# A change to a kernel

A Trainium2 kernel in raw Bass. Each change is traced through the code before it is run; then its result is given, and at the end why.

## The inputs

From the reference program:

~~~python
D_MODEL = 1024
BATCH = 1
SEQ = 256
DEPTH = 2
N_EVEN = (DEPTH + 1) // 2
N_ODD = DEPTH // 2
NORM_EPS = 1e-5
SSD_HEADS = 16
SSD_HEAD_DIM = 64
SSD_INNER = SSD_HEADS * SSD_HEAD_DIM
SSD_GROUPS = 2
SSD_STATE = 128
SSD_CONV = 4
SSD_CHUNK = 128
SSD_CONV_DIM = SSD_INNER + 2 * SSD_GROUPS * SSD_STATE
DT_MIN = 1e-3
DT_MAX = 1e-1
MOBA_HEADS = 8
MOBA_HEAD_DIM = 128
MOBA_INNER = MOBA_HEADS * MOBA_HEAD_DIM
MOBA_BLOCK = 256
MOBA_TOPK = 3
MOBA_QCHUNK = 32
Z_END = SSD_INNER
XBC_END = Z_END + SSD_CONV_DIM
DT_END = XBC_END + SSD_HEADS
Q_END = DT_END + MOBA_INNER
K_END = Q_END + MOBA_INNER
V_END = K_END + MOBA_INNER
EVEN_IN = V_END + MOBA_INNER
EVEN_MIX = SSD_INNER + MOBA_INNER
DIL_HEADS = 16
DIL_HEAD_DIM = 128
DIL_INNER = DIL_HEADS * DIL_HEAD_DIM
DIL_PATTERNS = ((128, 1), (512, 4), (2048, 16))
DIL_QBLOCK = 128
ODD_IN = 4 * DIL_INNER
kernel_name = 'hybrid_ssd_moba_dilated'
_drawn_inputs = setup_inputs
def setup_inputs(seed: int = 0) -> dict:
    key = jax.random.key(seed)
    ks = jax.random.split(key, 16)
    f32 = jnp.float32
    def nrm(k, shape, scale):
        return jax.random.normal(k, shape, f32) * scale
    x = nrm(ks[0], (BATCH, SEQ, D_MODEL), 1.0)
    even_norm = 1.0 + nrm(ks[1], (N_EVEN, D_MODEL), 0.02)
    even_w_in = nrm(ks[2], (N_EVEN, D_MODEL, EVEN_IN), D_MODEL ** -0.5)
    ssd_conv_w = nrm(ks[3], (N_EVEN, SSD_CONV, SSD_CONV_DIM), SSD_CONV ** -0.5)
    ssd_conv_b = nrm(ks[4], (N_EVEN, SSD_CONV_DIM), 0.02)
    dt0 = jnp.exp(jax.random.uniform(ks[5], (N_EVEN, SSD_HEADS), f32, math.log(DT_MIN), math.log(DT_MAX)))
    ssd_dt_bias = dt0 + jnp.log(-jnp.expm1(-dt0))
    ssd_a_log = jnp.log(jax.random.uniform(ks[6], (N_EVEN, SSD_HEADS), f32, 1.0, 16.0))
    ssd_d = 1.0 + nrm(ks[7], (N_EVEN, SSD_HEADS), 0.02)
    ssd_norm = 1.0 + nrm(ks[8], (N_EVEN, SSD_INNER), 0.02)
    even_w_out = nrm(ks[9], (N_EVEN, EVEN_MIX, D_MODEL), EVEN_MIX ** -0.5)
    odd_norm = 1.0 + nrm(ks[10], (N_ODD, D_MODEL), 0.02)
    odd_w_in = nrm(ks[11], (N_ODD, D_MODEL, ODD_IN), D_MODEL ** -0.5)
    odd_w_out = nrm(ks[12], (N_ODD, DIL_INNER, D_MODEL), DIL_INNER ** -0.5)
    final_norm = 1.0 + nrm(ks[13], (D_MODEL,), 0.02)
    return {'x': x, 'even_norm': even_norm, 'even_w_in': even_w_in, 'ssd_conv_w': ssd_conv_w,
            'ssd_conv_b': ssd_conv_b, 'ssd_dt_bias': ssd_dt_bias, 'ssd_a_log': ssd_a_log,
            'ssd_d': ssd_d, 'ssd_norm': ssd_norm, 'even_w_out': even_w_out,
            'odd_norm': odd_norm, 'odd_w_in': odd_w_in, 'odd_w_out': odd_w_out,
            'final_norm': final_norm}
def setup_inputs(seed=0):
    import zlib
    import numpy as np
    out = dict(_drawn_inputs(seed))
    spreads = {}
    factors = {'even_norm': 2.849,
     'ssd_conv_b': 3.601,
     'ssd_d': 24.595,
     'ssd_norm': 5.301,
     'odd_norm': 8.0,
     'final_norm': 7.501}
    for name, (base, spread) in spreads.items():
        noise = np.random.default_rng([zlib.crc32(name.encode()), seed]).standard_normal(out[name].shape)
        drawn = base * np.exp(spread * noise) if base else spread * noise
        out[name] = jnp.asarray(drawn.astype(out[name].dtype))
    for name, factor in factors.items():
        out[name] = (out[name] * factor).astype(out[name].dtype)
    return out
~~~

## The kernel

This version passes the check below. Parts that the changes do not touch are left out, as marked.

~~~python
from contextlib import ExitStack
import concourse.bass as bass
from concourse import mybir
P = 128
D_MODEL, SEQ = 1024, 256
KT = D_MODEL // P
NT = SEQ // P
SSD_HEADS, SSD_INNER, SSD_STATE, SSD_GROUPS, CONV = 16, 1024, 128, 2, 4
MOBA_HEADS, DIL_HEADS, HD = 8, 16, 128
IT0, IT1 = MOBA_HEADS // 2, DIL_HEADS // 2
CW = 256
CF = KT * CW
OUT_CHUNKS = 2048 // CW
X, Z, Q0, K0, V0, G0, PER0 = 0, 1, 2, 3, 4, 5, 6
# ... lines 15 to 25 left out
HEADS_PER_IT = SSD_HEADS // IT0
CPAR = 2 * (CONV + 1) + 2
BLK = 3 * P
SCALE = float(HD) ** -0.5
EPS = 1e-5
# ... lines 31 to 40 stand in the diff
P_CONV, P_EVEN = 0, (IT0 + 2) * CPAR
P_ODD, P_SSD = P_EVEN + KT, P_EVEN + 2 * KT
P_DTB, P_ALOG = P_EVEN + 3 * KT, P_EVEN + 3 * KT + NT * SSD_HEADS
N_PAR = P_ALOG + NT * SSD_HEADS
class Chunk:
    def __init__(self, layer, i, j):
        if layer == 0 and isinstance(i, int) and N_PRE + PER0 * i + j >= N_L1:
            layer, j, i = 1, N_PRE + PER0 * i + j - N_L1, 0
        self.layer = layer
        if layer == 0:
            self.n = i * PER0 + (N_PRE + j)
            self.slot = (N_PRE + j) % RING0
            self.use = i * (PER0 // RING0) + (N_PRE + j) // RING0
            self.ring = RING0
        else:
            self.n = i * PER1 + (N_L1 + j)
            self.slot = SLOTS1[j % RING1]
            self.use = i + (USED1[self.slot] + j // RING1)
            self.ring = RING1
        self.landed = self.use * 16 + 16
        self.freed = self.n - (self.ring - 1)
        self.waits = not isinstance(self.n, int) or self.freed > 0
        self.exists = not isinstance(self.n, int) or self.n < N_ALL
class Chain:
    def __init__(self, eng, sem):
        self.eng, self.sem, self.base, self.k = eng, sem, 0, 0
    def restart(self, base):
        self.base, self.k = base, 0
    def mark(self, ins):
        ins.then_inc(self.sem, 1)
        self.k += 1
        return self.base + self.k
    def wait(self, mark):
        self.eng.wait_ge(self.sem, mark)
def build(nc, w_all, w_dt, x_in, par_in, con_in, gains_dram, out):
    with ExitStack() as ctx:
        def sb(name, shape, dt=F32):
            return ctx.enter_context(nc.sbuf_tensor(name, shape, dt))
        def sem(name):
            return ctx.enter_context(nc.semaphore(name))
        raw = sb("raw", [P, RING1, CF])
        w_hi = sb("w_hi", [P, RING1, CF], F32R)
        w_lo = sb("w_lo", [P, RING1, CF], F32R)
        xT = sb("xT", [P, KT, SEQ])
# ... lines 85 to 88 left out
        hn_hi = sb("hn_hi", [P, KT, SEQ], F32R)
# ... lines 90 to 92 left out
        xg_hi, xg_lo = y_hi, y_lo
# ... lines 94 to 96 left out
        con = sb("con", [P, N_CONST])
        par = sb("par", [P, N_PAR])
# ... lines 99 to 101 left out
        v_t = sb("v_t", [P, NT, 2 * HD])
        gate2 = sb("gate2", [P, 2 * SEQ])
        rb = gate2[:, 0:SEQ]
        s_m = sb("s_m", [P, 2, BLK])
        neg_max = sb("neg_max", [P, 2, NT])
        pace = sb("pace", [P, 2])
        p_sum = sb("p_sum", [P, 2, NT])
        p_inv = sb("p_inv", [P, 2, NT])
        pT = sb("pT", [P, 2, BLK])
        conv = sb("conv", [P, 2, SEQ])
        xs = sb("xs", [P, 2, SEQ])
        b_s = sb("b_s", [P, SSD_GROUPS, SEQ])
        c_s = sb("c_s", [P, SSD_GROUPS, SEQ])
        z2 = sb("z2", [P, 2 * SEQ])
        decay = sb("decay", [P, 2, BLK])
        g_m = sb("g_m", [P, IT0, BLK])
        wd = sb("wd", [P, KT * SSD_HEADS])
        wd_hi = sb("wd_hi", [P, KT, SSD_HEADS], F32R)
# ... lines 120 to 125 stand in the diff
        ac_hl = sb("ac_hl", [P, 2, NH], F32R)
        cum_s = sb("cum_s", [P, NH])
        cblk = sb("cblk", [P, SSD_HEADS, 3])
        it_par = sb("it_par", [P, CPAR])
        it_c = sb("it_c", [P, HEADS_PER_IT, 3])
        it_dt = sb("it_dt", [P, NT, HEADS_PER_IT])
        it_ac = sb("it_ac", [P, 2 * NT, HEADS_PER_IT], F32R)
        eps_t = sb("eps_t", [P, 2])
        nv = sb("nv", [P, 5, 4])
        row_ms = sb("row_ms", [P, 4])
        bank = [ctx.enter_context(nc.psum_tensor(f"bank{b}", [P, 512], F32)) for b in range(8)]
        CUM, O_PS, Y_PS, S_PS, T_PS = [bank[2], bank[3]], bank[4], bank[5], bank[6], bank[7]
        D_PS = bank[3]
# ... lines 139 to 144 stand in the diff
        squared = work[:, D_MODEL:2 * D_MODEL]
        x_out = xT[:].rearrange("p k t -> p (k t)")
        def w3(t, slot):
            return t[:, slot, :].rearrange("p (k c) -> p k c", k=KT)
        def w_out(t, slot):
            return t[:, slot, :].rearrange("p (r c) -> p r c", r=2)
        landed = [sem(f"landed{s}") for s in range(RING1)]
        x_in_a, x_in_b, par_in_s, wd_in = (
            sem("x_in_a"), sem("x_in_b"), sem("par_landed"), sem("wd_landed"))
        hi_ready, lo_ready = sem("hi_ready"), sem("lo_ready")
        mm_done = sem("mm_done")
        act_evac, dve_evac = sem("act_evac"), sem("dve_evac")
        s_done, s_free = sem("s_done"), sem("s_free")
        exp_done, p_ready = sem("exp_done"), sem("p_ready")
        t_done, t_ready = sem("t_done"), sem("t_ready")
        o_done, yf_ready = sem("o_done"), sem("yf_ready")
        yhi_ready, y_ready = sem("yhi_ready"), sem("y_ready")
        tap_bias, conv_tanh, taps_halved = sem("tap_bias"), sem("conv_tanh"), sem("taps_halved")
        xs_ready, xt_done, xdt_ready = sem("xs_ready"), sem("xt_done"), sem("xdt_ready")
        tanh_z, tanh_g = sem("tanh_z"), sem("tanh_g")
        staged, cum_done, sub_done = sem("staged"), sem("cum_done"), sem("sub_done")
        dec_ready, m_ready, yd_done = sem("dec_ready"), sem("m_ready"), sem("yd_done")
        u_ready = sem("u_ready")
        bc_done, gm_ready = sem("bc_done"), sem("gm_ready")
        dt_mm, dt_abs, dt_exp, ac_ready, cs_done, a_ready, wd_hi_s, wd_ready = (
            sem("dt_mm"), sem("dt_abs"), sem("dt_exp"), sem("ac_ready"), sem("cs_done"),
            sem("a_ready"), sem("wd_hi_ready"), sem("wd_ready"))
        eps_ready = sem("eps_ready")
        bank_sq, sums_ready = sem("bank_sq"), sem("sums_ready")
        ms_done, sd_ready, r_ready = sem("ms_done"), sem("sd_ready"), sem("r_ready")
        row_sq, ms_ready, out_ready = sem("row_sq"), sem("ms_ready"), sem("out_ready")
        first_half, hi_half, lo_half = sem("first_half"), sem("hi_half"), sem("lo_half")
        id_in, mask_in, gains_in = sem("id_landed"), sem("masks_landed"), sem("gains_landed")
# ... lines 178 to 183 stand in the diff
        block = ctx.enter_context(nc.Block())
        def cols(norm):
            return NT * SSD_GROUPS if norm == 1 else NT
        @block.sync
        def _(sync):
            def load(c):
                if c.waits:
                    sync.wait_ge(lo_ready, c.freed)
                sync.dma_start(raw[:, c.slot, :], w_all[:, bass.ds(c.n, 1), :]).then_inc(landed[c.slot], 16)
            half, first = KT // 2, Chunk(0, 0, -2)
            sync.dma_start(par[:], par_in).then_inc(par_in_s, 16)
            sync.dma_start(xT[:, 0:half, :], x_in[:, 0:half, :]).then_inc(x_in_a, 16)
            sync.dma_start(raw[:, first.slot, 0:CF // 2], w_all[:, first.n, 0:CF // 2]).then_inc(first_half, 16)
            sync.dma_start(xT[:, half:KT, :], x_in[:, half:KT, :]).then_inc(x_in_b, 16)
            sync.dma_start(raw[:, first.slot, CF // 2:], w_all[:, first.n, CF // 2:]).then_inc(
                landed[first.slot], 16)
            sync.dma_start(con[:, 0:C_M0], con_in[:, 0:C_M0]).then_inc(id_in, 16)
            sync.dma_start(wd[:], w_dt).then_inc(wd_in, 16)
            load(Chunk(0, 0, -1))
            load(Chunk(0, 0, 0))
            sync.dma_start(con[:, C_M0:], con_in[:, C_M0:]).then_inc(mask_in, 16)
# ... lines 205 to 214 left out
            sync.wait_ge(hn_ready, 3 * KT)
# ... lines 216 to 224 left out
        def _(pe):
            def three(ps, a_hi, a_lo, m_hi, m_lo, start, stop, **kw):
                pe.matmul(ps, a_hi, m_hi, start=start, stop=False, **kw)
                pe.matmul(ps, a_hi, m_lo, start=False, stop=False, **kw)
                return pe.matmul(ps, a_lo, m_hi, start=False, stop=stop, **kw)
# ... lines 230 to 238 left out
            def project_v(c, t, pb, raw_x=False):
                ts = slice(t * P, t * P + P)
# ... lines 241 to 279 left out
            def cum(h, i):
                n = i * HEADS_PER_IT + h
                if h == 0:
                    pe.wait_ge(staged, i + 1)
                if not (isinstance(n, int) and n < 2):
                    pe.wait_ge(sub_done, n - 1)
                ps = CUM[h % 2]
                for c, cs in ((0, slice(0, P)), (1, slice(P, BLK))):
                    for part in range(2):
                        last = pe.matmul(ps[:, cs], it_ac[:, part * NT + c, h:h + 1].to_broadcast([P, P]),
                                         tri_r[:, 0:cs.stop - cs.start], start=part == 0, stop=part == 1)
                last.then_inc(cum_done, 1)
            def x_to_tokens(i):
                pe.wait_ge(xs_ready, i + 3)
                if isinstance(i, int) and i == 0:
                    pe.wait_ge(gm_ready, 1)
# ... lines 296 to 313 left out
            def bc_scores():
                pe.wait_ge(xs_ready, 2)
                for g, ps in ((0, S_PS), (1, T_PS)):
                    pe.matmul(ps[:, 0:SEQ], b_s[:, g, 0:P], c_s[:, g, :], start=True, stop=True)
                    last = pe.matmul(ps[:, SEQ:BLK], b_s[:, g, P:SEQ], c_s[:, g, P:SEQ], start=True, stop=True)
                last.then_inc(bc_done, 1)
            def layer0(i, first):
                heads = (i - 1) * 2
                c = [Chunk(0, i, j) for j in range(PER0)]
                pe.wait_ge(lo_ready, c[X].n + 1)
# ... lines 324 to 327 left out
                project(c[X], 0, 0, first)
                if not first:
                    scores(0, heads)
                project(c[X], 1, 0, first).then_inc(mm_done, 1)
                if not first:
                    scores(1, heads + 1)
# ... lines 334 to 355 stand in the diff
                if not first:
                    attend(1, heads + 1)
                cum(2, i)
                pe.wait_ge(lo_ready, c[K0].n + 1)
                pe.wait_ge(dve_evac, i * 3 + 4)
                project(c[K0], 0, 1)
                cum(3, i)
                project(c[K0], 1, 1).then_inc(mm_done, 1)
                pe.wait_ge(lo_ready, c[V0].n + 1)
# ... lines 365 to 371 left out
                pe.wait_ge(lo_ready, c[G0].n + 1)
# ... lines 373 to 375 left out
            def layer1(i, first):
# ... lines 377 to 379 left out
                pe.wait_ge(lo_ready, c[Q1].n + 1)
# ... lines 381 to 393 left out
                pe.wait_ge(lo_ready, c[K1].n + 1)
# ... lines 395 to 406 left out
                pe.wait_ge(lo_ready, c[V1].n + 1)
# ... lines 408 to 414 left out
                pe.wait_ge(lo_ready, c[G1].n + 1)
                pe.wait_ge(act_evac, act0 + 2)
                project(c[G1], 0, 1, before=lambda k: pe.wait_ge(hn_ready, 2 * KT + k + 1) if first else None)
                project(c[G1], 1, 1).then_inc(mm_done, 1)
            def project_out(j, tiles, c, hooks, y_need):
                pe.wait_ge(lo_ready, c.n + 1)
# ... lines 421 to 440 left out
            def project_final(j, c, hooks):
                if j == 0:
                    for q, b in enumerate(ACC_BANKS):
# ... lines 444 to 448 left out
                        for k in range(KT // 2):
                            last = pe.matmul(bank[b][:, k * P:(k + 1) * P], xT[:, k0 + k, t * P:(t + 1) * P],
                                             ident, start=k == 0, stop=False, skip_group_check=True)
                        if q in hooks:
                            hooks[q]()
                pe.wait_ge(lo_ready, c.n + 1)
                pe.wait_ge(y_ready, IT0 + j + 1)
                hi, lo = w_out(w_hi, c.slot), w_out(w_lo, c.slot)
                for q, b in enumerate(ACC_BANKS):
                    ts, ds = slice(q // 2 * P, (q // 2 + 1) * P), slice(q % 2 * 512, (q % 2 + 1) * 512)
                    for r in range(2):
                        last = three(bank[b][:], y_hi[:, 2 * j + r, ts], y_lo[:, 2 * j + r, ts],
# ... lines 461 to 468 left out
            def cum_sums():
                pe.wait_ge(ac_ready, 1)
                pe.matmul(D_PS[:, CS0:CS0 + NH], tri, ac[:], start=True, stop=True)
                pe.matmul(D_PS[:, CS0 + NH:CS0 + NH + SSD_HEADS], ones, ac[:, 0:SSD_HEADS],
                          start=True, stop=True).then_inc(cs_done, 1)
            def first_tiles(k):
                pe.wait_ge(xg_ready, k + 1)
                pe.wait_ge(*((lo_half, 1) if k < KT // 2 else (lo_ready, 1)))
# ... lines 477 to 494 stand in the diff
                layer0(i, False)
            h0 = MOBA_HEADS - 2
            pe.wait_ge(act_evac, 3 * IT0 - 1)
            pe.wait_ge(sub_done, SSD_HEADS)
# ... lines 499 to 502 left out
            for j in range(OUT_CHUNKS):
                if order[j] < KT:
                    pe.wait_ge(hn_ready, KT + order[j] + 2)
# ... lines 506 to 508 left out
                project_out(j, order[j], Chunk(0, IT0, j), hooks.get(j, {}), need)
# ... lines 510 to 521 left out
        def _(act):
            def split_hi(c):
                if not c.exists:
                    return
                act.wait_ge(landed[c.slot], c.landed)
                if c.waits:
                    act.wait_ge(mm_done, c.freed)
                act.activation(w_hi[:, c.slot, :], raw[:, c.slot, :], ACT.Copy).then_inc(hi_ready, 1)
            def gained_hi(k, at):
                act.activation(xg_hi[:, k, :], xT[:, k, :], ACT.Copy,
                               scale=par[:, at + k:at + k + 1]).then_inc(xghi_ready, 1)
# ... lines 533 to 536 left out
            def norm_hi(dst, base, ks=range(KT)):
                for k in ks:
                    act.wait_ge(scaled, base + k + 1)
                    act.activation(dst[:, k, :], sq[:, k, :], ACT.Copy).then_inc(hnhi_ready, 1)
# ... lines 541 to 546 left out
            def take_t(h, count):
                act.wait_ge(t_done, count + 1)
                act.activation(pT[:, h, :], T_PS[:, 0:BLK], ACT.Copy).then_inc(t_ready, 1)
            def conv_start(c, pb, taps):
                if isinstance(c.n, int):
                    act.wait_ge(rescaled, c.n + 1)
                else:
                    act.wait_ge(mm_done, c.n + 1)
                for t in range(2):
                    o = (CONV + 1) * t
                    last = act.activation(conv[:, t, :], bank[pb][:, t * SEQ:(t + 1) * SEQ], ACT.Identity,
                                          bias=taps[:, o + CONV:o + CONV + 1], scale=taps[:, o + 3:o + 4])
                last.then_inc(tap_bias, 1)
# ... lines 560 to 565 left out
            def y_high(tile, count):
                act.wait_ge(yf_ready, count)
                act.activation(y_hi[:, tile, :], gate2[:].rearrange("p (a t) -> p a t", a=2),
                               ACT.Copy).then_inc(yhi_ready, 1)
            def take(dst, c, pb, scale=1.0):
                act.wait_ge(mm_done, c.n + 1)
                act.activation(dst, bank[pb][:], ACT.Copy, scale=scale).then_inc(act_evac, 1)
# ... lines 573 to 577 left out
            def layer0(i, first):
                heads = (i - 1) * 2
                c = [Chunk(0, i, j) for j in range(PER0 + 2)]
                prev = Chunk(0, i, -1)
                if first:
                    act.wait_ge(xs_ready, 1)
# ... lines 584 to 598 stand in the diff
                conv_end(i * 3 + 3, xs)
                split_hi(c[Z + 2])
                dec(0, i)
                if first:
                    act.wait_ge(rescaled, c[Z].n + 1)
                tanh_of(z2[:], c[Z], 1, tanh_z)
# ... lines 605 to 607 left out
                split_hi(c[Q0 + 2])
# ... lines 609 to 614 left out
                split_hi(c[K0 + 2])
                dec(3, i)
                take(flat(kT), c[K0], 1)
                split_hi(c[V0 + 2])
# ... lines 619 to 622 left out
            def layer1(i, first):
# ... lines 624 to 657 left out
                split_hi(c[G1 + 2])
# ... lines 659 to 661 left out
            first, half = Chunk(0, 0, -2), KT // 2
            act.wait_ge(par_in_s, 16)
            act.wait_ge(x_in_a, 16)
            for k in range(half):
                gained_hi(k, P_EVEN)
            act.wait_ge(first_half, 16)
            act.activation(w_hi[:, first.slot, 0:CF // 2], raw[:, first.slot, 0:CF // 2],
                           ACT.Copy).then_inc(hi_half, 1)
            act.wait_ge(x_in_b, 16)
            for k in range(half, KT):
                gained_hi(k, P_EVEN)
            act.wait_ge(landed[first.slot], first.landed)
            act.activation(w_hi[:, first.slot, CF // 2:], raw[:, first.slot, CF // 2:],
                           ACT.Copy).then_inc(hi_ready, 1)
            act.wait_ge(id_in, 16)
            for t in range(2):
                last = act.activation(tri_r[:, t * P:(t + 1) * P], tri, ACT.Copy)
# ... lines 679 to 695 stand in the diff
            h0 = MOBA_HEADS - 2
            o = [Chunk(0, IT0, j) for j in range(-1, OUT_CHUNKS + 2)]
            act.wait_ge(u_ready, IT0)
            tanh_of(gate2[:], o[0], 1, tanh_g)
            split_hi(o[3])
# ... lines 701 to 703 left out
            split_hi(o[4])
            take_t(0, h0)
            take_t(1, h0 + 1)
            for k in range(4):
                act.wait_ge(scaled, KT + k + 1)
                act.activation(y_hi[:, k, :], sq[:, k, :], ACT.Copy).then_inc(hnhi_ready, 1)
            split_hi(o[5])
            for k in range(4, KT):
                act.wait_ge(scaled, KT + k + 1)
                act.activation(y_hi[:, k, :], sq[:, k, :], ACT.Copy).then_inc(hnhi_ready, 1)
            y_high(slice(2 * KT - 2, 2 * KT), IT0)
            split_hi(o[6])
# ... lines 716 to 720 left out
            for k, b in enumerate(ACC_BANKS):
# ... lines 722 to 724 left out
                act.activation(sq[:, 2 * b:2 * b + 2, :], xT[:, 2 * b:2 * b + 2, :], ACT.Square).then_inc(bank_sq, 1)
# ... lines 726 to 752 left out
        def _(dve):
            ch = Chain(dve, dve_chain)
            def split_lo(c):
                if not c.exists:
                    return
                dve.wait_ge(hi_ready, c.n + 1)
                dve.tensor_tensor(w_lo[:, c.slot, :], raw[:, c.slot, :], w_hi[:, c.slot, :].bitcast(F32),
                                  ALU.subtract).then_inc(lo_ready, 1)
# ... lines 761 to 765 left out
            def newton(n):
# ... lines 767 to 774 left out
                dve.tensor_tensor(nv[:, 3, n], nv[:, 2, n], nv[:, 4, n], ALU.mult).then_inc(r_ready, 1)
            def scale_tile(src, k, gains, norm):
                g = (k // 4) * SEQ if norm == 1 else 0
                dve.scalar_tensor_tensor(out=sq[:, k, :], in0=src[:, k, :], scalar=par[:, gains + k:gains + k + 1],
                                         in1=Y_PS[:, g:g + SEQ], op0=ALU.mult, op1=ALU.mult).then_inc(scaled, 1)
            def norm_lo(dst_hi, dst_lo, k, base):
                dve.wait_ge(hnhi_ready, base + k + 1)
                dve.tensor_tensor(dst_lo[:, k, :], sq[:, k, :], dst_hi[:, k, :].bitcast(F32),
                                  ALU.subtract).then_inc(hn_ready, 1)
            def gained_lo(k, at, n):
                dve.wait_ge(xghi_ready, n)
                dve.scalar_tensor_tensor(out=xg_lo[:, k, :], in0=xT[:, k, :], scalar=par[:, at + k:at + k + 1],
                                         in1=xg_hi[:, k, :].bitcast(F32), op0=ALU.mult,
                                         op1=ALU.subtract).then_inc(xg_ready, 1)
# ... lines 789 to 791 left out
            def rescale(ap):
                dve.tensor_tensor(ap, ap, rb.unsqueeze(1).to_broadcast([P, 2, SEQ]), ALU.mult).then_inc(rescaled, 1)
            def rescale_bank(c, pb):
                dve.wait_ge(mm_done, c.n + 1)
                rescale(bank[pb][:].rearrange("p (a t) -> p a t", a=2))
# ... lines 797 to 809 left out
            def gate_of(c, count):
                dve.wait_ge(tanh_g, count)
                dve.scalar_tensor_tensor(out=gate2[:], in0=gate2[:], scalar=1.0, in1=bank[1][:], op0=ALU.add,
                                         op1=ALU.mult).then_inc(dve_evac, 1)
            def gated(heads):
                dve.wait_ge(o_done, heads + 2)
                dve.scalar_tensor_tensor(out=gate2[:], in0=O_PS[:], scalar=0.5, in1=gate2[:], op0=ALU.mult,
                                         op1=ALU.mult).then_inc(yf_ready, 1)
            def y_low(tile, count):
                dve.wait_ge(yhi_ready, count)
                dve.tensor_tensor(y_lo[:, tile, :], gate2[:].rearrange("p (a t) -> p a t", a=2),
                                  y_hi[:, tile, :].bitcast(F32), ALU.subtract).then_inc(y_ready, 1)
            def conv_taps(n, pb, taps):
                dve.wait_ge(tap_bias, n)
                marks = [None, None]
                for k in range(CONV - 1):
                    shift = CONV - 1 - k
                    for t in range(2):
                        o = (CONV + 1) * t
                        if k:
                            ch.wait(marks[t])
                        last = dve.scalar_tensor_tensor(
                            out=conv[:, t, shift:], in0=bank[pb][:, t * SEQ:(t + 1) * SEQ - shift],
                            scalar=taps[:, o + k:o + k + 1], in1=conv[:, t, shift:], op0=ALU.mult, op1=ALU.add)
                        if k < CONV - 2:
                            marks[t] = ch.mark(last)
                last.then_inc(dve_evac, 1)
            def conv_silu(n, dst):
                dve.wait_ge(conv_tanh, n)
                dve.scalar_tensor_tensor(out=dst, in0=dst, scalar=1.0, in1=conv[:], op0=ALU.add,
                                         op1=ALU.mult).then_inc(xs_ready, 1)
            def sub(h, i):
                if not (isinstance(i, int) and i * HEADS_PER_IT + h < 2):
                    dve.wait_ge(m_ready, i * HEADS_PER_IT + (h - 1))
                dve.wait_ge(cum_done, i * HEADS_PER_IT + (h + 1))
                three = CUM[h % 2][:, 0:BLK].rearrange("p (b l) -> p b l", b=3)
                ch.wait(ch.mark(dve.tensor_tensor(decay[:, h % 2, :].rearrange("p (b l) -> p b l", b=3), three,
                                                  it_c[:, h, :].unsqueeze(2).to_broadcast([P, 3, P]),
                                                  ALU.subtract)))
                dve.tensor_scalar(decay[:, h % 2, :], decay[:, h % 2, :], 0.0, None,
                                  ALU.min).then_inc(sub_done, 1)
            def weigh(h, i):
                dve.wait_ge(dec_ready, i * HEADS_PER_IT + (h + 1))
                dve.tensor_tensor(m_t[:, h, :], decay[:, h % 2, :], g_flat[:, bass.ds(i * BLK, BLK)],
                                  ALU.mult).then_inc(m_ready, 1)
            def stage(i):
                if not (isinstance(i, int) and i == 0):
                    dve.wait_ge(cum_done, i * HEADS_PER_IT)
                hs = bass.ds(i * HEADS_PER_IT, HEADS_PER_IT)
                dve.tensor_copy(it_par[:], par[:, bass.ds(i * CPAR + (P_CONV + 2 * CPAR), CPAR)])
                dve.tensor_copy(it_c[:], cblk[:, hs, :])
                dve.tensor_copy(it_dt[:], dt[:, :, hs])
                dve.tensor_copy(it_ac[:], ac_hl[:].bitcast(F32).rearrange("p a (c h) -> p (a c) h", c=NT)
                                [:, :, hs]).then_inc(staged, 1)
                dve.wait_ge(staged, i + 1)
            def layer0(i, first):
# ... lines 866 to 901 stand in the diff
                dve.wait_ge(xt_done, i + 1)
                dve.tensor_tensor(xdt.rearrange("p t (h c) -> p (t h) c", h=HEADS_PER_IT),
                                  S_PS[:].rearrange("p (a c) -> p a c", c=64),
                                  it_dt[:].rearrange("p t h -> p (t h)").unsqueeze(2)
                                  .to_broadcast([P, NT * HEADS_PER_IT, 64]), ALU.mult).then_inc(xdt_ready, 1)
                weigh(1, i)
                sub(2, i)
                split_lo(c[Q0 + 2])
                if not first:
                    gated(heads)
                sub(3, i)
                weigh(2, i)
                split_lo(c[K0 + 2])
# ... lines 915 to 917 left out
                split_lo(c[V0 + 2])
# ... lines 919 to 924 left out
                dve.tensor_tensor(ssd_u[:, bass.ds(i * 2, 2), :], xs[:], z2[:].rearrange("p (a t) -> p a t", a=2),
                                  ALU.mult).then_inc(u_ready, 1)
                split_lo(c[G0 + 2])
            def layer1(i, first):
# ... lines 929 to 943 left out
                split_lo(c[K1 + 2])
                split_lo(c[V1 + 2])
# ... lines 946 to 952 left out
                split_lo(c[G1 + 2])
                if not first:
                    y_low(bass.ds(i * 2 - 2, 2), i + IT0)
            def prepare_cum():
                dve.wait_ge(cs_done, 1)
                H = SSD_HEADS
                ch.wait(ch.mark(dve.tensor_copy(cum_s[:], D_PS[:, CS0:CS0 + NH])))
                dve.tensor_copy(cblk[:, :, 0:1], cum_s[:, 0:H].unsqueeze(2))
                dve.tensor_tensor(cblk[:, :, 1:2], cum_s[:, 0:H].unsqueeze(2),
                                  D_PS[:, CS0 + NH:CS0 + NH + H].unsqueeze(2), ALU.subtract)
# ... lines 963 to 971 stand in the diff
                def low(k):
                    for d in range(2):
                        gained_lo(2 * ACC_BANKS[k] + d, P_ODD, KT + 2 * k + d + 1)
                for k, b in enumerate(ACC_BANKS):
# ... lines 976 to 979 left out
                    x2 = xT[:, 2 * b:2 * b + 2, :]
# ... lines 981 to 989 left out
            slot = Chunk(0, 0, -2).slot
            for half, hi_sem, lo_sem in ((0, hi_half, lo_half), (1, hi_ready, lo_ready)):
                for k in range(half * (KT // 2), (half + 1) * (KT // 2)):
                    gained_lo(k, P_EVEN, k + 1)
                cs = slice(half * (CF // 2), (half + 1) * (CF // 2))
                dve.wait_ge(hi_sem, 1)
                dve.tensor_tensor(w_lo[:, slot, cs], raw[:, slot, cs], w_hi[:, slot, cs].bitcast(F32),
                                  ALU.subtract).then_inc(lo_sem, 1)
            split_lo(Chunk(0, 0, -1))
# ... lines 999 to 1005 stand in the diff
                m = ch.mark(dve.scalar_tensor_tensor(out=v[:, hs], in0=D_PS[:, DT0 + hs.start:DT0 + hs.stop],
                                                     scalar=nv[:, 3, t:t + 1],
                                                     in1=par[:, P_DTB + hs.start:P_DTB + hs.stop],
                                                     op0=ALU.mult, op1=ALU.add))
# ... lines 1010 to 1024 stand in the diff
                layer0(i, False)
                assert ch.k == MARKS0, ch.k
            ch.restart(base + (IT0 - 1) * MARKS0)
            h0 = MOBA_HEADS - 2
            o = [Chunk(0, IT0, j) for j in range(-1, OUT_CHUNKS + 2)]
            gate_of(None, IT0)
            split_lo(o[3])
# ... lines 1032 to 1036 left out
            split_lo(o[4])
            dve.wait_ge(rb_done, 2)
            for k in range(5):
                if k < 4:
                    scale_tile(ssd_u, k, P_SSD, 1)
                if k:
                    norm_lo(y_hi, y_lo, k - 1, KT)
# ... lines 1044 to 1055 left out
            base = ch.base + ch.k
# ... lines 1057 to 1076 left out
            for t in range(NT):
                n = slice(t, t + 1)
# ... lines 1079 to 1082 left out
                dve.tensor_scalar(nv[:, 1, n], nv[:, 4, n], 1.0 / D_MODEL, EPS, ALU.mult, ALU.add).then_inc(ms_ready, 1)
# ... lines 1084 to 1086 left out
                for h in range(2):
                    q = 2 * t + h
                    dve.scalar_tensor_tensor(out=x_out[:, q * 512:(q + 1) * 512], in0=bank[ACC_BANKS[q]][:],
                                             scalar=nv[:, 3, n], in1=gains[:, h * 512:(h + 1) * 512],
                                             op0=ALU.mult, op1=ALU.mult).then_inc(out_ready, 1)
        @block.gpsimd
        def _(pool):
            ch = Chain(pool, pool_chain)
            def in_turn(ins):
                ch.wait(ch.mark(ins))
            def squares(dst, src):
# ... lines 1098 to 1105 stand in the diff
            half = KT // 2
            pool.wait_ge(x_in_a, 16)
            squares(sq[:, 0:half, :], xT[:, 0:half, :])
            pool.wait_ge(x_in_b, 16)
            squares(sq[:, half:KT, :], xT[:, half:KT, :])
            in_turn(add(sq[:, 0:4, :], sq[:, 0:4, :], sq[:, 4:8, :]))
            in_turn(add(sq[:, 0:2, :], sq[:, 0:2, :], sq[:, 2:4, :]))
            add(sq[:, 0, :], sq[:, 0, :], sq[:, 1, :]).then_inc(sums_ready, 1)
            pool.wait_ge(wd_hi_s, 1)
            pool.tensor_tensor(wd_lo[:], wd[:].rearrange("p (k h) -> p k h", k=KT), wd_hi[:].bitcast(F32),
                               ALU.subtract).then_inc(wd_ready, 1)
            cp = par[:, P_CONV:P_CONV + (IT0 + 2) * CPAR].rearrange("p (n c) -> p n c", c=CPAR)
# ... lines 1118 to 1123 stand in the diff
            in_turn(pool.tensor_tensor(zz, z, z, ALU.mult))
            in_turn(pool.tensor_scalar(acc, zz, 1.0 / 17, None, ALU.mult))
            for odd in (15, 13, 11, 9, 7, 5, 3):
                in_turn(pool.tensor_scalar(acc, acc, 1.0 / odd, None, ALU.add))
                in_turn(pool.tensor_tensor(acc, acc, zz, ALU.mult))
            in_turn(pool.tensor_scalar(acc, acc, 1.0, 2.0, ALU.add, ALU.mult))
            in_turn(pool.tensor_tensor(acc, acc, z, ALU.mult))
            in_turn(pool.tensor_scalar(v, v, 0.0, None, ALU.max))
            d = dt[:].rearrange("p t h -> p (t h)")
            in_turn(pool.tensor_tensor(d, acc, v, ALU.add))
            pool.wait_ge(a_ready, 1)
            in_turn(pool.tensor_tensor(ac[:], d, a_exp[:], ALU.mult))
            in_turn(pool.tensor_scalar(ac[:], ac[:], -1.0, None, ALU.mult))
# ... lines 1137 to 1144 stand in the diff
                pool.wait_ge(u_ready, i + 1)
                squares(u_sq[:], ssd_u[:, 2 * i:2 * i + 2, :])
                both = u_sq[:, 0, :] if a else acc
                in_turn(add(both, u_sq[:, 0, :], u_sq[:, 1, :]))
                if i == IT0 - 1:
# ... lines 1150 to 1158 left out
            norm_lo(2 * KT)
def constants():
    import numpy as np
    con = np.zeros((P, N_CONST), np.float32)
    con[:, C_ID:C_ID + P] = np.eye(P)
# ... lines 1164 to 1175 left out
def kernel(**inputs):
# ... lines 1177 to 1205 left out
    par = np.zeros((P, N_PAR), np.float32)
# ... lines 1207 to 1215 left out
    par[:, P_DTB:P_DTB + NT * SSD_HEADS] = np.tile(a["ssd_dt_bias"][0], NT)
    par[:, P_ALOG:P_ALOG + NT * SSD_HEADS] = np.tile(a["ssd_a_log"][0], NT)
# ... lines 1218 to 1226 left out
~~~

## The check

Each version is built for the chip and then run in the instruction-level simulator with its race detector on. The run must end, and the outputs must be finite and agree with the reference within bounds. A version can fail by a data race, a semaphore race, a deadlock, NaN or inf, wrong values, a read of memory that it has not written, or a refusal by the build. The simulator fills memory that was never written with NaN and refuses most reads of bytes that still belong to an earlier tile.

## Change 1, to the kernel above

~~~diff
--- before.py
+++ after.py
@@ -31,10 +31,10 @@
 BIG = 1e30
 F32, F32R = mybir.dt.float32, mybir.dt.float32r
 ALU, ACT = mybir.AluOpType, mybir.ActivationFunctionType
-C_ID, C_TRI, C_ONE, C_TRI2, C_M0 = 0, P, 2 * P, 3 * P, 4 * P
+C_ID, C_TRI, C_ONE, C_TRI2, C_INV = 0, P, 2 * P, 3 * P, 4 * P
+C_M0 = C_INV + 2
 C_M1 = C_M0 + BLK
-C_INV = C_M1 + BLK
-N_CONST = C_INV + 2
+N_CONST = C_M1 + BLK
 DT0 = 0
 CS0 = DT0 + NT * SSD_HEADS
 MARKS0, MARKS1 = 12, 2
@@ -120,6 +120,7 @@
         wd_lo = sb("wd_lo", [P, KT, SSD_HEADS], F32R)
         NH = NT * SSD_HEADS
         sp = sb("sp", [P, 8, NH])
+        dt_rows = pT[0:SSD_HEADS, 0, 0:SEQ]
         dt = sb("dt", [P, NT, SSD_HEADS])
         a_exp = sb("a_exp", [P, NH])
         ac = sb("ac", [P, NH])
@@ -139,6 +140,7 @@
         ident, tri, ones = con[:, C_ID:C_ID + P], con[:, C_TRI:C_TRI + P], con[:, C_ONE:C_ONE + P]
         causal3 = con[:, C_TRI:C_TRI + BLK]
         mask = [con[:, C_M0:C_M0 + BLK], con[:, C_M1:C_M1 + BLK]]
+        par0 = par[:, P_CONV + 2 * CPAR:]
         g_flat = g_m[:].rearrange("p i c -> p (i c)")
         sums = {0: sq[:, 0:1, :], 1: g_sum[:].rearrange("p (g t) -> p g t", g=SSD_GROUPS), 2: sq[:, 2 * ACC_BANKS[0]:2 * ACC_BANKS[0] + 1, :]}
         gains = work[:, 0:D_MODEL]
@@ -178,6 +180,7 @@
         xghi_ready, xg_ready = sem("xghi_ready"), sem("xg_ready")
         rescaled = sem("rescaled")
         rec_ready, pool_chain = sem("rec_ready"), sem("pool_chain")
+        dt_copied, dt_flipped, gm_copied = sem("dt_copied"), sem("dt_flipped"), sem("gm_copied")
         rb_done, scaled, hnhi_ready, hn_ready = sem("rb_done"), sem("scaled"), sem("hnhi_ready"), sem("hn_ready")
         acc_done, x_ready = sem("acc_done"), sem("x_ready")
         dve_chain, out_landed = sem("dve_chain"), sem("out_landed")
@@ -334,22 +337,23 @@
                 pe.wait_ge(lo_ready, c[Z].n + 1)
                 pe.wait_ge(dve_evac, i * 3 + 2)
                 project(c[Z], 0, 1, first)
-                if first:
-                    cum_sums()
-                    bc_scores()
-                else:
+                if not first:
                     flip(0, heads)
                     cum(0, i)
                 project(c[Z], 1, 1, first).then_inc(mm_done, 1)
                 if first:
-                    cum(0, i)
+                    cum_sums()
+                    bc_scores()
                 else:
                     flip(1, heads + 1)
-                cum(1, i)
+                    cum(1, i)
                 pe.wait_ge(lo_ready, c[Q0].n + 1)
                 pe.wait_ge(dve_evac, i * 3 + 3)
                 project(c[Q0], 0, 0, before=lambda k: pe.wait_ge(hn_ready, k + 1) if first else None)
-                if not first:
+                if first:
+                    cum(0, i)
+                    cum(1, i)
+                else:
                     attend(0, heads)
                 x_to_tokens(i)
                 project(c[Q0], 1, 0).then_inc(mm_done, 1)
@@ -477,18 +481,20 @@
             project(Chunk(0, 0, -2), 0, 0, True, before=first_tiles)
             project(Chunk(0, 0, -2), 1, 0, True).then_inc(mm_done, 1)
             pe.wait_ge(id_in, 16)
-            pe.wait_ge(mask_in, 16)
             mean_squares(0)
             pe.wait_ge(wd_ready, 1)
-            for t in range(NT):
-                for k in range(KT):
-                    ts = slice(t * P, (t + 1) * P)
-                    last = three(D_PS[:, DT0 + t * SSD_HEADS:DT0 + (t + 1) * SSD_HEADS], xg_hi[:, k, ts], xg_lo[:, k, ts],
-                                 wd_hi[:, k, :], wd_lo[:, k, :], k == 0, k == KT - 1)
+            for k in range(KT):
+                last = three(D_PS[0:SSD_HEADS, 0:SEQ], wd_hi[:, k, :], wd_lo[:, k, :],
+                             xg_hi[:, k, :], xg_lo[:, k, :], k == 0, k == KT - 1)
             last.then_inc(dt_mm, 1)
             spread(0)
             pe.wait_ge(lo_ready, 2)
             project(Chunk(0, 0, -1), 0, 1, True)
+            pe.wait_ge(dt_copied, 1)
+            for t in range(NT):
+                last = pe.transpose(D_PS[:, DT0 + t * SSD_HEADS:DT0 + (t + 1) * SSD_HEADS],
+                                    dt_rows[:, t * P:(t + 1) * P], ident[0:SSD_HEADS, 0:SSD_HEADS])
+            last.then_inc(dt_flipped, 1)
             project(Chunk(0, 0, -1), 1, 1, True).then_inc(mm_done, 1)
             layer0(0, True)
             with pe.Fori(1, IT0) as i:
@@ -584,15 +590,16 @@
                     conv_start(prev, 1, par[:, P_CONV + CPAR:P_CONV + 2 * CPAR])
                     split_hi(c[X + 2])
                     conv_end(2, c_s)
-                    norm_hi(hn_hi, 0)
+                    norm_hi(hn_hi, 0, range(KT // 2, KT))
                 else:
                     act.wait_ge(u_ready, i)
                     tanh_of(gate2[:], prev, 1, tanh_g)
                     split_hi(c[X + 2])
                     exps(0, heads)
-                act.wait_ge(staged, i + 1)
+                if not first:
+                    act.wait_ge(staged, i + 1)
                 act.wait_ge(xs_ready, i + 2)
-                conv_start(c[X], 0, it_par)
+                conv_start(c[X], 0, par0 if first else it_par)
                 if not first:
                     exps(1, heads + 1)
                     take_t(0, heads)
@@ -679,17 +686,20 @@
             act.wait_ge(wd_in, 16)
             act.activation(wd_hi[:], wd[:].rearrange("p (k h) -> p k h", k=KT), ACT.Copy).then_inc(wd_hi_s, 1)
             split_hi(Chunk(0, 0, -1))
+            split_hi(Chunk(0, 0, X))
             act.wait_ge(eps_ready, 1)
             root(0)
             act.preload_act_table(ACT.Exp)
             act.activation(a_exp[:], par[:, P_ALOG:P_ALOG + NH], ACT.Exp).then_inc(a_ready, 1)
+            act.wait_ge(dt_mm, 1)
+            act.activation(dt_rows, D_PS[0:SSD_HEADS, 0:SEQ], ACT.Copy).then_inc(dt_copied, 1)
             act.wait_ge(taps_halved, 1)
             conv_start(Chunk(0, 0, -2), 0, par[:, P_CONV:P_CONV + CPAR])
+            norm_hi(hn_hi, 0, range(KT // 2))
+            split_hi(Chunk(0, 0, Z))
             act.wait_ge(dt_abs, 1)
             act.activation(sp[:, 2, :], sp[:, 1, :], ACT.Exp, scale=-1.0).then_inc(dt_exp, 1)
-            split_hi(Chunk(0, 0, 0))
             conv_end(1, b_s)
-            split_hi(Chunk(0, 0, 1))
             layer0(0, True)
             with act.Fori(1, IT0) as i:
                 layer0(i, False)
@@ -866,36 +876,36 @@
                 heads = (i - 1) * 2
                 c = [Chunk(0, i, j) for j in range(PER0 + 2)]
                 if first:
-                    rescale_bank(Chunk(0, 0, -1), 1)
                     conv_taps(2, 1, par[:, P_CONV + CPAR:])
                     split_lo(c[X + 2])
                     conv_silu(2, c_s[:])
-                    for k in range(KT):
+                    rescale_bank(c[X], 0)
+                    for k in range(KT // 2, KT):
                         scale_tile(xT, k, P_EVEN, 0)
-                    rescale_bank(c[X], 0)
+                    conv_taps(i + 3, 0, par0)
+                    rescale_bank(c[Z], 1)
+                    conv_silu(i + 3, xs[:])
                     prepare_cum()
+                    stage(i)
+                    prepare_gm()
+                    split_lo(c[Z + 2])
+                    sub(0, i)
+                    sub(1, i)
+                    dve.wait_ge(hn_ready, KT)
                 else:
                     gate_of(None, i)
-                stage(i)
-                if not first:
+                    stage(i)
                     soft_scores(0, heads, 0)
                     split_lo(c[X + 2])
                     normalise(0, heads)
                     soft_scores(1, heads + 1, 0)
-                if first:
-                    prepare_gm()
-                conv_taps(i + 3, 0, it_par)
-                if not first:
+                    conv_taps(i + 3, 0, it_par)
                     normalise(1, heads + 1)
-                sub(0, i)
-                conv_silu(i + 3, xs[:])
-                split_lo(c[Z + 2])
-                sub(1, i)
-                if first:
-                    dve.wait_ge(hn_ready, KT)
+                    sub(0, i)
+                    conv_silu(i + 3, xs[:])
+                    split_lo(c[Z + 2])
+                    sub(1, i)
                 weigh(0, i)
-                if first:
-                    rescale_bank(c[Z], 1)
                 dve.wait_ge(tanh_z, i + 1)
                 dve.scalar_tensor_tensor(out=z2[:], in0=z2[:], scalar=1.0, in1=bank[1][:], op0=ALU.add,
                                          op1=ALU.mult).then_inc(dve_evac, 1)
@@ -963,9 +973,8 @@
                 ch.wait(ch.mark(dve.tensor_copy(cblk[:, :, 2:3], cum_s[:, H:2 * H].unsqueeze(2))))
             def prepare_gm():
                 dve.wait_ge(bc_done, 1)
-                for k in range(IT0):
-                    ps = S_PS if k < IT0 // 2 else T_PS
-                    last = dve.tensor_tensor(g_m[:, k, :], ps[:, 0:BLK], causal3, ALU.mult)
+                for g, ps in ((0, S_PS), (1, T_PS)):
+                    last = dve.tensor_tensor(g_m[:, g * (IT0 // SSD_GROUPS), :], ps[:, 0:BLK], causal3, ALU.mult)
                 last.then_inc(gm_ready, 1)
                 dve.wait_ge(gm_ready, 1)
             def add_residual():
@@ -999,7 +1008,11 @@
             inverse_root(0)
             take_rb(0)
             rescale_bank(Chunk(0, 0, -2), 0)
-            dve.wait_ge(dt_mm, 1)
+            for k in range(KT // 2):
+                scale_tile(xT, k, P_EVEN, 0)
+            dve.wait_ge(taps_halved, 1)
+            conv_taps(1, 0, par[:, P_CONV:])
+            dve.wait_ge(dt_flipped, 1)
             v, mag, e, s = (sp[:, k, :] for k in range(4))
             for t in range(NT):
                 hs = slice(t * SSD_HEADS, (t + 1) * SSD_HEADS)
@@ -1010,15 +1023,16 @@
             ch.wait(m)
             dve.scalar_tensor_tensor(out=mag, in0=v, scalar=-1.0, in1=v, op0=ALU.mult,
                                      op1=ALU.max).then_inc(dt_abs, 1)
-            dve.wait_ge(taps_halved, 1)
-            conv_taps(1, 0, par[:, P_CONV:])
+            rescale_bank(Chunk(0, 0, -1), 1)
             dve.wait_ge(dt_exp, 1)
             ch.wait(ch.mark(dve.tensor_scalar(s, e, 2.0, None, ALU.add)))
             dve.reciprocal(s, s).then_inc(rec_ready, 1)
-            split_lo(Chunk(0, 0, 0))
             conv_silu(1, b_s[:])
-            split_lo(Chunk(0, 0, 1))
+            dve.wait_ge(lo_ready, Chunk(0, 0, X).n + 1)
+            split_lo(Chunk(0, 0, Z))
             layer0(0, True)
+            dve.wait_ge(gm_copied, 1)
+            dve.wait_ge(mask_in, 16)
             base = ch.base + ch.k
             with dve.Fori(1, IT0) as i:
                 ch.restart(i * MARKS0 + (base - MARKS0))
@@ -1098,8 +1112,8 @@
                 in_turn(pool.tensor_tensor(dst, src, src, ALU.mult))
             def add(dst, a, b):
                 return pool.tensor_tensor(dst, a, b, ALU.add)
-            def norm_lo(base):
-                for k in range(KT):
+            def norm_lo(base, ks=range(KT)):
+                for k in ks:
                     pool.wait_ge(hnhi_ready, base + k + 1)
                     pool.tensor_tensor(hn_lo[:, k, :], sq[:, k, :], hn_hi[:, k, :].bitcast(F32),
                                        ALU.subtract).then_inc(hn_ready, 1)
@@ -1118,6 +1132,12 @@
             cp = cp[:, :, 0:2 * (CONV + 1)]
             pool.wait_ge(par_in_s, 16)
             pool.tensor_scalar(cp, cp, 0.5, None, ALU.mult).then_inc(taps_halved, 1)
+            c = Chunk(0, 0, X)
+            pool.wait_ge(hi_ready, c.n + 1)
+            pool.wait_ge(lo_ready, c.n)
+            pool.tensor_tensor(w_lo[:, c.slot, :], raw[:, c.slot, :], w_hi[:, c.slot, :].bitcast(F32),
+                               ALU.subtract).then_inc(lo_ready, 1)
+            norm_lo(0, range(KT // 2))
             v, e, s, z, zz, acc = (sp[:, k, :] for k in (0, 2, 3, 4, 5, 6))
             pool.wait_ge(rec_ready, 1)
             in_turn(pool.tensor_tensor(z, e, s, ALU.mult))
@@ -1137,8 +1157,13 @@
             in_turn(pool.tensor_scalar(ac_hl[:, 0, :], ac[:], 1.0, None, ALU.mult))
             pool.tensor_tensor(ac_hl[:, 1, :], ac[:], ac_hl[:, 0, :].bitcast(F32),
                                ALU.subtract).then_inc(ac_ready, 1)
-            norm_lo(0)
+            norm_lo(0, range(KT // 2, KT))
             per = IT0 // SSD_GROUPS
+            pool.wait_ge(gm_ready, 1)
+            for i in range(IT0):
+                if i % per:
+                    last = pool.tensor_copy(g_m[:, i, :], g_m[:, i - i % per, :])
+            last.then_inc(gm_copied, 1)
             for i in range(IT0):
                 g, a = i // per, i % per
                 acc = g_sum[:, g * SEQ:(g + 1) * SEQ]
~~~

### Trace

1. Hunks in order.
- Constants: `C_INV` becomes 4P = 512, `C_M0` 514, `C_M1` 898, `N_CONST` 1282.
- `dt_rows` is a view of `pT`, 16 partitions by 256 columns. `par0` is a view of `par`. Three semaphores are new.
- PE `layer0` first trip: `cum_sums` and `bc_scores` move behind `project(c[Z], 1, 1)`; `cum(0)` and `cum(1)` move behind the first Q0 projection.
- PE prologue: the `mask_in` wait goes, dt is computed as rows in `D_PS[0:16, 0:256]`, and two transposes follow.
- ACT: `norm_hi` is split in halves, the X and Z splits move, dt is copied, and `par0` replaces `it_par` on trip 0.
- DVE: first trip reordered, `prepare_gm` writes two slices, prologue reordered, two waits before the loop.
- Pool: takes the `w_lo` split of chunk X, halves of `norm_lo`, and the `g_m` copies.

2. Constants. The old total is 512 + 384 + 384 + 2 = 1282, the same as the new one. The first DMA carries `con[:, 0:C_M0]`, columns 0 to 513, now including `C_INV`. PE waits `id_in` before `mean_squares(0)`, so dropping `mask_in` there leaves the inverse constants covered. `causal3` is columns 128 to 511, also in the first DMA. DVE reads it behind `bc_done`, which PE signals after `id_in`. The masks are first needed by `soft_scores` in the loop, behind `dve.wait_ge(mask_in, 16)`. Its body is left out.

3. The dt product. `wd_hi[:, k, :]` is [128,16] stationary and `xg_hi[:, k, :]` is [128,256] moving, giving [16,256] in one bank of fp32. `three` computes hi·hi + hi·lo + lo·hi in either role. Eight k steps share one start and one stop. `wd_ready` and the earlier `first_tiles` waits cover the operands. Nothing printed puts another group in bank 3 during this; where `mean_squares` writes is left out.

4. Copy and flip. ACT waits `dt_mm`, reads `D_PS[0:16, 0:256]` and writes `dt_rows`. PE waits `dt_copied` before transposing, so the overwrite of columns 0 to 31 is ordered after the read. Each transpose takes [16,128] with a [16,16] identity to [128,16]; all 32 columns get all 128 partitions. The Trainium skill's PSUM page says an fp32 transpose goes to PSUM in its input dtype, so F32 is consistent. Could the second transpose's flag hurt the first? Clearing touches bits, not data, and nothing accumulates. DVE waits `dt_flipped`, then scales each token by `nv[:, 3, t]`. `pT` is next written by `take_t` behind `t_done`, later in PE order.

5. Prologue waits, looking for a cycle. PE signals `dt_mm` before `spread(0)`, so ACT's copy needs nothing later from PE. ACT then needs `taps_halved` (Pool, before its new waits) and `rescaled` 1 (DVE after `take_rb`). DVE puts out `scaled` 1 to 4, then waits `tap_bias` 1 from that `conv_start`. Next it waits `dt_flipped`; PE needs `lo_ready` 2 and `dt_copied` 1, both already issued. ACT's `norm_hi` for 0 to 3 has its `scaled` values. `split_hi(Z)` is n=3 taking the ring as 3 (`RING0` is left out), waiting `mm_done` 1. Then `dt_abs` to `dt_exp` closes, `rescale_bank(-1)` needs `mm_done` 2, and PE gives it after the flips. No cycle.

6. `lo_ready` now has two incrementing engines. DVE gives 1 and 2. Pool waits `hi_ready` 3 and `lo_ready` 2, then gives 3. DVE waits `lo_ready` 3 before `split_lo(Z)` gives 4. Can any other increment satisfy PE's wait for 3? None can come before Pool's, since DVE's next is behind `dve.wait_ge(lo_ready, Chunk(0, 0, X).n + 1)`. Sync reloads slot 2 with n=5 at `lo_ready` 3, after Pool has read it. The later write of `w_lo` slot 2 by DVE for n=5 comes behind `hi_ready` 6, itself behind `mm_done` 3.

7. Pool order. Its `norm_lo` for 0 to 3 needs `hnhi_ready` 1 to 4, available before ACT waits for `dt_abs`. Then `rec_ready`, whose DVE predecessors need no Pool product beyond `taps_halved`. The wait for `lo_ready` 3 sits after `rec_ready` on DVE and Pool reaches that split earlier, so it closes too. Pool gives `ac_ready`, then the second `norm_lo` half. `hn_ready` runs 1 to 8, all from Pool.

8. First trip on DVE. `conv_taps(2)` needs `tap_bias` 2; ACT's `conv_start(prev)` needs `xs_ready` 1 and `rescaled` 2, both given. `split_lo(Q0)` needs `hi_ready` 5, given right after. `rescale_bank(c[X], 0)` needs `mm_done` 3: PE has `lo_ready` 3, and bank 0 is free once `conv_taps(1)` ends. `rescaled` becomes 3, tiles 4 to 7 give `scaled` 5 to 8, ACT converts them, and then `conv_start(c[X], 0, par0)`. `par0` starts at `P_CONV + 2 * CPAR`, the slice `stage(0)` copies, already halved. `conv_taps(3)` gives `dve_evac` 3.

9. `rescale_bank(c[Z], 1)` needs `mm_done` 4. PE gives it before `cum_sums`, needing only `lo_ready` 4 and `dve_evac` 2. `rescaled` becomes 4, matching `act.wait_ge(rescaled, c[Z].n + 1)`. Then `conv_silu(3)`. `prepare_cum` waits `cs_done`, which needs `ac_ready`; Pool reaches it without this DVE code. `cum_sums` overwrites bank 3 after DVE's read of the dt columns, by way of `rec_ready`.

10. The moved `cum(0)` and `cum(1)`. PE first runs Q0's first half, needing `lo_ready` 5, `dve_evac` 3 and `hn_ready` up to 8: all are issued without `cum_done`. Then `staged` 1 comes from DVE after `prepare_cum`, whose reads of bank 3 are done before `cum(1)` writes it. `stage(0)` has no `cum_done` wait. DVE's `sub(0)` and `sub(1)` get 1 and 2 before PE stops in `x_to_tokens`, whose `xs_ready` 3 and `gm_ready` 1 are already past on DVE. `split_lo(c[Z + 2])` needs `hi_ready` 6, which ACT reaches after `conv_end`. No loop of waits forms here.

11. `dve.wait_ge(hn_ready, KT)` still stands before `weigh(0)`, so if `m_t` shares bytes with `sq` or the normalised inputs the protection stays; its definition is left out. ACT lost the `staged` wait on trip 0, but its printed trip-0 conv reads only `par0`, and `dec` is behind `sub_done`.

12. `g_m`. DVE writes slices 0 and 2; Pool copies 0 to 1 and 2 to 3 after `gm_ready`. Trip 0 reads slice 0 only, concurrently with Pool's read, which is harmless. Only the last copy signals. The GPSIMD page says each core starts the next instruction after finishing its share of the previous one, and completion needs all eight, so the last one covers both. DVE waits `gm_copied` before the loop reads slices 1 to 3. Both banks' reads precede `gm_ready`, so `x_to_tokens` may reuse `S_PS`.

13. Chain counts. Loop marks stay as they were: the non-first branch keeps its calls in the same order, and `base` is computed from `ch.base + ch.k` after trip 0. `conv_taps` on `par0` adds the same marks.

14. Weighing. No step left a fault. The riskiest new access is Pool's write of `w_lo` for chunk X with its shared `lo_ready` increment; `pool.wait_ge(lo_ready, c.n)` together with DVE's wait for `n + 1` closes it. The residual risk lies in left-out bank uses of `mean_squares` and aliases of `m_t`. The forecast is that the version passes.

Verdict before the run: it passes the check (chance of passing: 83 in 100).

### Result

The version passed the check.

## Why change 1 passed

A near version failed with a data race:

~~~text
RaceCondition: Single-core race (core 0)
READ(con) without proper synchronization with prior op WRITE(con) that updates masks_landed to 16, but this READ only waited on masks_landed >= 0. The prior op is SDMA packets on HWDGE queue of SP (qSPDynamicHW) engines 0,1,2,3,4,5,6,7,8,9,10,11,12,13,14,15 (#9 on engine 0).
Prior Instruction I-61 :  SP DMACopy out=[dt.float32@con_set+512:[[1282, 128], [1, 770]]] in=[dt.float32@con_in_set+512:[[1282, 128], [1, 770]]] queue=qSPDynamicHW mode=Copy oob_is_err=True cce_op=AluOpType.bypass single_packet=False ant_dge_precooked=True  update:S[masks_landed]+=16
[cut]
~~~

From that version to this one:

~~~diff
--- before.py
+++ after.py
@@ -32,8 +32,8 @@
 F32, F32R = mybir.dt.float32, mybir.dt.float32r
 ALU, ACT = mybir.AluOpType, mybir.ActivationFunctionType
-C_ID, C_TRI, C_ONE, C_TRI2, C_M0 = 0, P, 2 * P, 3 * P, 4 * P
+C_ID, C_TRI, C_ONE, C_TRI2, C_INV = 0, P, 2 * P, 3 * P, 4 * P
+C_M0 = C_INV + 2
 C_M1 = C_M0 + BLK
-C_INV = C_M1 + BLK
-N_CONST = C_INV + 2
+N_CONST = C_M1 + BLK
 DT0 = 0
 CS0 = DT0 + NT * SSD_HEADS
@@ -1029,7 +1029,9 @@
             dve.reciprocal(s, s).then_inc(rec_ready, 1)
             conv_silu(1, b_s[:])
+            dve.wait_ge(lo_ready, Chunk(0, 0, X).n + 1)
             split_lo(Chunk(0, 0, Z))
             layer0(0, True)
             dve.wait_ge(gm_copied, 1)
+            dve.wait_ge(mask_in, 16)
             base = ch.base + ch.k
             with dve.Fori(1, IT0) as i:
@@ -1133,4 +1135,5 @@
             c = Chunk(0, 0, X)
             pool.wait_ge(hi_ready, c.n + 1)
+            pool.wait_ge(lo_ready, c.n)
             pool.tensor_tensor(w_lo[:, c.slot, :], raw[:, c.slot, :], w_hi[:, c.slot, :].bitcast(F32),
                                ALU.subtract).then_inc(lo_ready, 1)
~~~

The easiest place to break was the set of reads of `con` after the PE prologue lost `pe.wait_ge(mask_in, 16)`. `con` lands by two DMAs: `con[:, 0:C_M0]` raises `id_landed`, and `con[:, C_M0:]` raises `masks_landed`. In the passing version `C_INV` is 512 and `C_M0` is 514, so the first DMA carries the two inverse constants, and `pe.wait_ge(id_in, 16)` stands before `mean_squares(0)`. The masks, columns 514 to 1281, are covered for the DVE loop by `dve.wait_ge(mask_in, 16)`.

The near version had `C_M0` at 512 and `C_INV` at 1280, and lacked that DVE wait. The message's prior write starts at 512 with 770 columns, 512 to 1281, so `C_INV` and both masks came with `masks_landed`. The read had waited only for `masks_landed >= 0`. The message does not name the reader: likely the PE's read of the inverse constants in `mean_squares(0)`, whose body is left out. The DVE mask reads, if `soft_scores` makes them as its left-out body suggests, had no wait of their own on `masks_landed` there. The two `lo_ready` waits in the same diff order the shared increments and touch no read of `con`; the message says nothing about them. The rule, from the message and the DMA page: a wait for a DMA's own full count orders a read of the bytes it wrote, and the semaphore of a DMA issued before it, such as `id_landed` here, does not.

The trace in hindsight. The forecast was right. Step 2 decided it: it counted columns 0 to 513 in the first DMA, placed `C_INV` behind `id_in`, and put the masks behind `dve.wait_ge(mask_in, 16)`. Steps 2, 3, 5 and 11 rest partly on left-out text: the body of `soft_scores`, the bank use of `mean_squares`, the value of `RING0`, and the definition of `m_t`. The pass settles those doubts for the simulator only; a chip was not run. Step 14 named the shared `lo_ready` as the riskiest access, while the near run's message concerns `con`, which step 2 had closed.

To carry over. When a change drops a wait on a DMA's semaphore, list every column range that DMA carries and check that each reader, on each engine, still waits for the semaphore of the DMA that brings its columns, or for a signal that another engine gives after such a wait (as DVE does here with `bc_done`, which PE signals after `id_in`), including constants stored beyond the part the semaphore is named for.
